# Expert down projection moved from fp32 matmuls to three fp16 high/low products, with weight and hidden splitting on the scalar and vector engines

A Trainium2 kernel in raw Bass, reviewed for correctness before it was run.

## The reference

~~~python
import jax
import jax.numpy as jnp
from jax import lax
import numpy as np
D_MODEL = 1024
BATCH = 1
SEQ = 256
DEPTH = 2
N_META = 16
M_HEADS = 4
M_DQK = 128
M_DV = D_MODEL // M_HEADS
CHUNK = 64
PAD_FRONT = CHUNK - N_META
CONV_WIDTH = D_MODEL
CONV_K = 3
N_GROUPS = 4
EXP_PER_GROUP = 4
N_EXPERTS = N_GROUPS * EXP_PER_GROUP
TOP_K = 2
D_EXPERT = 256
EPS = 1e-6
F_BIAS = 3.0
QK_W = M_HEADS * M_DQK
V_W = M_HEADS * M_DV
IN_WIDTHS = (QK_W, QK_W, V_W, M_HEADS, M_HEADS, V_W, CONV_WIDTH, CONV_WIDTH, CONV_WIDTH, CONV_WIDTH)
IN_TOTAL = sum(IN_WIDTHS)
kernel_name = 'hybrid_mlstm_shortconv_hmoe'
def rmsnorm(x, g):
    xf = x.astype(jnp.float32)
    y = xf * lax.rsqrt(jnp.mean(xf * xf, axis=-1, keepdims=True) + EPS)
    return (y * g.astype(jnp.float32)).astype(x.dtype)
def mlstm_chunkwise(q, k, v, ig, lf):
    Bsz, H, T, Dqk = q.shape
    Dv = v.shape[-1]
    nc = T // CHUNK
    def to_chunks(a):
        a = a.reshape((Bsz, H, nc, CHUNK) + a.shape[3:])
        return jnp.moveaxis(a, 2, 0)
    causal = jnp.tril(jnp.ones((CHUNK, CHUNK), dtype=bool))
    def step(carry, xs):
        C, n, m = carry
        qc, kc, vc, ic, fc = xs
        b = jnp.cumsum(fc, axis=-1)
        log_d = b[..., :, None] - b[..., None, :] + ic[..., None, :]
        log_d = jnp.where(causal, log_d, -jnp.inf)
        inter = b + m[..., None]
        m_t = jnp.maximum(inter, jnp.max(log_d, axis=-1))
        dmat = jnp.exp(log_d - m_t[..., None])
        s = jnp.einsum('bhtd,bhsd->bhts', qc, kc) * dmat
        e_inter = jnp.exp(inter - m_t)
        num = jnp.einsum('bhts,bhsv->bhtv', s, vc) + e_inter[..., None] * jnp.einsum('bhtd,bhdv->bhtv', qc, C)
        den = jnp.sum(s, axis=-1) + e_inter * jnp.einsum('bhtd,bhd->bht', qc, n)
        h = num / jnp.maximum(jnp.abs(den), jnp.exp(-m_t))[..., None]
        bL = b[..., -1]
        log_w = bL[..., None] - b + ic
        m_new = jnp.maximum(bL + m, jnp.max(log_w, axis=-1))
        w = jnp.exp(log_w - m_new[..., None])
        decay = jnp.exp(bL + m - m_new)
        C = decay[..., None, None] * C + jnp.einsum('bhs,bhsd,bhsv->bhdv', w, kc, vc)
        n = decay[..., None] * n + jnp.einsum('bhs,bhsd->bhd', w, kc)
        return (C, n, m_new), h
    init = (jnp.zeros((Bsz, H, Dqk, Dv), jnp.float32),
            jnp.zeros((Bsz, H, Dqk), jnp.float32),
            jnp.zeros((Bsz, H), jnp.float32))
    _, hs = lax.scan(step, init, (to_chunks(q), to_chunks(k), to_chunks(v), to_chunks(ig), to_chunks(lf)))
    return jnp.moveaxis(hs, 0, 2).reshape(Bsz, H, T, Dv)
def hybrid_mixer(h, w_in, b_if, conv_w, mh_gain, w_out):
    Bsz, L, _ = h.shape
    f32 = jnp.float32
    split_at = [int(s) for s in np.cumsum(IN_WIDTHS)[:-1]]
    q, k, v, ig, fg, g_m, cx, cb, cc, g_c = jnp.split(h @ w_in, split_at, axis=-1)
    def heads(a, d):
        return a.reshape(Bsz, L, M_HEADS, d).transpose(0, 2, 1, 3).astype(f32)
    q = heads(q, M_DQK) * (M_DQK ** -0.5)
    k = heads(k, M_DQK)
    v = heads(v, M_DV)
    ig = (ig.astype(f32) + b_if[:M_HEADS].astype(f32)).transpose(0, 2, 1)
    lf = jax.nn.log_sigmoid(fg.astype(f32) + b_if[M_HEADS:].astype(f32)).transpose(0, 2, 1)
    pad4 = ((0, 0), (0, 0), (PAD_FRONT, 0), (0, 0))
    pad3 = ((0, 0), (0, 0), (PAD_FRONT, 0))
    hm = mlstm_chunkwise(jnp.pad(q, pad4), jnp.pad(k, pad4), jnp.pad(v, pad4),
                         jnp.pad(ig, pad3, constant_values=-jnp.inf),
                         jnp.pad(lf, pad3))[:, :, PAD_FRONT:]
    hm = hm * lax.rsqrt(jnp.mean(hm * hm, axis=-1, keepdims=True) + EPS)
    hm = hm.transpose(0, 2, 1, 3).reshape(Bsz, L, V_W) * mh_gain.astype(f32)
    y_m = jax.nn.sigmoid(g_m.astype(f32)) * hm
    u = cc * cx
    up = jnp.pad(u, ((0, 0), (CONV_K - 1, 0), (0, 0)))
    conv = sum(conv_w[j] * up[:, j:j + L] for j in range(CONV_K))
    y_c = jax.nn.sigmoid(g_c) * (cb * conv)
    return (y_m.astype(h.dtype) + y_c) @ w_out
def hier_moe(h, w_group, b_group, w_router, b_router, w_gate, w_up, w_down):
    Bsz, L, D = h.shape
    f32 = jnp.float32
    t = h.reshape(-1, D)
    gl = (t @ w_group).astype(f32) + b_group.astype(f32)
    gp = jax.nn.softmax(gl, axis=-1)
    g_val, g_idx = lax.top_k(gp, 1)
    el = ((t @ w_router).astype(f32) + b_router.astype(f32)).reshape(-1, N_GROUPS, EXP_PER_GROUP)
    el_sel = jnp.take_along_axis(el, g_idx[:, :, None], axis=1)[:, 0]
    top_v, top_i = lax.top_k(el_sel, TOP_K)
    w = jax.nn.softmax(top_v, axis=-1) * g_val
    eid = g_idx * EXP_PER_GROUP + top_i
    gate = jnp.sum(jax.nn.one_hot(eid, N_EXPERTS, dtype=f32) * w[..., None], axis=1)
    hid = jax.nn.silu(jnp.einsum('nd,edf->nef', t, w_gate)) * jnp.einsum('nd,edf->nef', t, w_up)
    hid = hid * gate.astype(hid.dtype)[:, :, None]
    y = jnp.einsum('nef,efd->nd', hid, w_down)
    return y.reshape(Bsz, L, D)
def setup_inputs(seed: int = 0) -> dict:
    key = jax.random.key(seed)
    ks = jax.random.split(key, 18)
    def nrm(k, shape, scale):
        return jax.random.normal(k, shape, jnp.float32) * scale
    b_if = jnp.concatenate([nrm(ks[4], (DEPTH, M_HEADS), 0.1),
                            F_BIAS + nrm(ks[5], (DEPTH, M_HEADS), 0.5)], axis=-1)
    return {
        'x': nrm(ks[0], (BATCH, SEQ, D_MODEL), 1.0),
        'meta_tokens': nrm(ks[1], (N_META, D_MODEL), 1.0),
        'norm_mix': 1.0 + nrm(ks[2], (DEPTH, D_MODEL), 0.05),
        'w_in': nrm(ks[3], (DEPTH, D_MODEL, IN_TOTAL), D_MODEL ** -0.5),
        'b_if': b_if,
        'conv_w': nrm(ks[6], (DEPTH, CONV_K, CONV_WIDTH), CONV_K ** -0.5),
        'mh_gain': 1.0 + nrm(ks[7], (DEPTH, V_W), 0.05),
        'w_out': nrm(ks[8], (DEPTH, D_MODEL, D_MODEL), D_MODEL ** -0.5),
        'norm_ffn': 1.0 + nrm(ks[9], (DEPTH, D_MODEL), 0.05),
        'w_group': nrm(ks[10], (DEPTH, D_MODEL, N_GROUPS), D_MODEL ** -0.5),
        'b_group': nrm(ks[11], (DEPTH, N_GROUPS), 0.01),
        'w_router': nrm(ks[12], (DEPTH, D_MODEL, N_EXPERTS), D_MODEL ** -0.5),
        'b_router': nrm(ks[13], (DEPTH, N_EXPERTS), 0.01),
        'w_gate': nrm(ks[14], (DEPTH, N_EXPERTS, D_MODEL, D_EXPERT), D_MODEL ** -0.5),
        'w_up': nrm(ks[15], (DEPTH, N_EXPERTS, D_MODEL, D_EXPERT), D_MODEL ** -0.5),
        'w_down': nrm(ks[16], (DEPTH, N_EXPERTS, D_EXPERT, D_MODEL), D_EXPERT ** -0.5),
        'norm_final': 1.0 + nrm(ks[17], (D_MODEL,), 0.05),
    }
def reference(x, meta_tokens, norm_mix, w_in, b_if, conv_w, mh_gain, w_out, norm_ffn,
              w_group, b_group, w_router, b_router, w_gate, w_up, w_down, norm_final):
    Bsz = x.shape[0]
    meta = jnp.broadcast_to(meta_tokens[None], (Bsz, N_META, D_MODEL)).astype(x.dtype)
    h = jnp.concatenate([meta, x], axis=1)
    for l in range(DEPTH):
        h = h + hybrid_mixer(rmsnorm(h, norm_mix[l]), w_in[l], b_if[l], conv_w[l], mh_gain[l], w_out[l])
        h = h + hier_moe(rmsnorm(h, norm_ffn[l]), w_group[l], b_group[l], w_router[l], b_router[l],
                         w_gate[l], w_up[l], w_down[l])
    return rmsnorm(h, norm_final)[:, N_META:]
_drawn_inputs = setup_inputs
def setup_inputs(seed=0):
    import zlib
    import numpy as np
    out = dict(_drawn_inputs(seed))
    spreads = {}
    factors = {'b_router': 2.761}
    for name, (base, spread) in spreads.items():
        noise = np.random.default_rng([zlib.crc32(name.encode()), seed]).standard_normal(out[name].shape)
        drawn = base * np.exp(spread * noise) if base else spread * noise
        out[name] = jnp.asarray(drawn.astype(out[name].dtype))
    for name, factor in factors.items():
        out[name] = (out[name] * factor).astype(out[name].dtype)
    return out
~~~

## The kernel before

This version passed the check below.

Parts that the change does not touch are left out, as marked.

~~~python
from contextlib import ExitStack
import concourse.bass as bass
from concourse import mybir
F32 = mybir.dt.float32
F16 = mybir.dt.float16
BF16 = mybir.dt.bfloat16
ALU = mybir.AluOpType
ACT = mybir.ActivationFunctionType
AX = mybir.AxisListType
P = 128
DEPTH = 2
D = 1024
KT = D // P
N_META = 16
SEQ = 256
T = N_META + SEQ
HEADS = 4
DV = D // HEADS
EPS = 1e-6
CONV_K = 3
N_GROUPS, PER_GROUP = 4, 4
EXPERTS = N_GROUPS * PER_GROUP
D_EXPERT = 256
FT = D_EXPERT // P
W_SCALE = 64.0
UNSCALE = 1.0 / W_SCALE
FAR = 1e30
TT = 3
TP = TT * P
T_START = [0, P, 2 * P]
T_SIZE = [P, P, T - 2 * P]
R_START = [0, P, T - P]
CAUSAL_AT = [0, T, T + (T - P)]
CAUSAL_W = [T, T - P, T - 2 * P]
CAUSAL = sum(CAUSAL_W)
Q, K, V0, GM0, CX0, CC0, CB0, GC0, PER_HEAD = 0, 1, 2, 4, 6, 8, 10, 12, 14
DENSE = HEADS * PER_HEAD + KT
RING = 7
SLOTS = 64
PAIRS = EXPERTS // 2
QUADS = EXPERTS // 4
H_PARTS = 4
ROUNDS = (T + SLOTS - 1) // SLOTS
KP = KT // 2
GU_TILES = 2 * KP
PER_PAIR = GU_TILES + 2 * FT
MOE = PAIRS * PER_PAIR
C_MIX = 0
C_FFN = C_MIX + KT
C_GAIN = C_FFN + KT
C_CONV = C_GAIN + KT
C_GATE = C_CONV + CONV_K * KT
C_ROUTE = C_GATE + KT * 2 * HEADS
N_ROUTE = N_GROUPS + EXPERTS
C_BIF = C_ROUTE + KT * N_ROUTE
C_BROUTE = C_BIF + 1
C_ALL = C_BROUTE + N_ROUTE
F_ROW = 32
GROWS = F_ROW + HEADS
OPEN = 1
# ... lines 61 to 72 left out
def build(nc, h_in, params, norm_final, dense_w, moe_w, out):
    with ExitStack() as ctx:
        def sb(name, shape, dt=F32):
            return ctx.enter_context(nc.sbuf_tensor(name, shape, dt))
        def pb(name, shape, dt=F32):
            return ctx.enter_context(nc.psum_tensor(name, shape, dt))
        def sem(name):
            return ctx.enter_context(nc.semaphore(name))
# ... lines 81 to 146 left out
        fresh = sb("fresh", [P, TT])
        gate_q = sb("gate_q", [P, 2, TT, 4], F16)
        slot_gate = sb("slot_gate", [P, 2])
        xn_hi = w_hi[:, RING - TT:, :]
        xn_lo = w_lo[:, RING - TT:, :]
        def gu_slot(p, i):
            return m_raw[:, p * GU_TILES + i, :]
        def down_slot(p, i):
            return m_raw[:, 2 * GU_TILES + i, :] if p == 0 else raw[:, i, :]
        xg = x_parts[:, :, :, :].rearrange("p a k t -> p (a k t)").bitcast(F32)[:, 0:KT * 4 * SLOTS]\
            .rearrange("p (k s) -> p k s", k=KT)
        sg = sig_m[:, :, :].rearrange("p a t -> p (a t)")[:, 0:2 * D_EXPERT].rearrange("p (a f) -> p a f", a=2)
        hid = sig_c[:, :, :].rearrange("p a t -> p (a t)")[:, 0:2 * D_EXPERT].rearrange("p (a f) -> p a f", a=2)
        hid_t = scratch[:, 0:2 * FT * P].rearrange("p (a f s) -> p a f s", a=2, f=FT)
        RT_AT = 2 * FT * P
        PICK_AT = RT_AT + 12 * TT * EXPERTS
        rt = scratch[:, RT_AT:PICK_AT].rearrange("p (i t e) -> p i t e", i=12, t=TT)
        pick = scratch[:, PICK_AT:PICK_AT + TT * 2 * SLOTS].bitcast(F16).rearrange("p (t s) -> p t s", t=TT)
        back = v_flat[:, 0:T].bitcast(F16).rearrange("p (a t) -> p a t", a=2)
        ys_hi = y_hi[:, :, :].rearrange("p k t -> p (k t)")[:, 0:2 * D].rearrange("p (a d) -> p a d", a=2)
        ys_lo = y_lo[:, :, :].rearrange("p k t -> p (k t)")[:, 0:2 * D].rearrange("p (a d) -> p a d", a=2)
        acc = [pb(f"acc{i}", [P, 512]) for i in range(2)]
        b_s = pb("b_s", [P, 512])
        b_t = pb("b_t", [P, 512])
        num = pb("num", [P, TT, 512])
        misc = pb("misc", [P, 512])
        misc_h = misc[:, :].bitcast(F16)
        BACK_AT = 64
        h_loaded = [sem(f"h_loaded{i}") for i in range(H_PARTS)]
        prm_loaded = sem("prm_loaded")
        consts = sem("consts")
        zeroed = sem("zeroed")
        padded = sem("padded")
        raw_landed = [sem(f"raw_landed{i}") for i in range(RING)]
        hi_done = sem("hi_done")
        lo_done = sem("lo_done")
        tiles_done = sem("tiles_done")
        gu_landed = [[sem(f"gu_landed{p}_{i}") for i in range(GU_TILES)] for p in range(2)]
        down_landed = [[sem(f"down_landed{p}_{i}") for i in range(2 * FT)] for p in range(2)]
        gu_done = sem("gu_done")
        down_done = sem("down_done")
        prep_done = sem("prep_done")
        sq_ready = sem("sq_ready")
        ms_ready = sem("ms_ready")
        ln_ready = sem("ln_ready")
        ms_tok_ready = sem("ms_tok_ready")
        ms_tok_summed = sem("ms_tok_summed")
        rstd_tok_ready = sem("rstd_tok_ready")
        rstd_ready = sem("rstd_ready")
        x_ready = sem("x_ready")
        x_hi_ready = sem("x_hi_ready")
        x_lo_ready = sem("x_lo_ready")
        gates_ready = sem("gates_ready")
        gate_step = sem("gate_step")
# ... lines 201 to 243 left out
        rounds_ready = sem("rounds_ready")
        gate_q_ready = sem("gate_q_ready")
        pick_ready_q = sem("pick_ready_q")
        gathered = sem("gathered")
        xg_ready = sem("xg_ready")
        slots_ps = sem("slots_ps")
        slot_gate_ready = sem("slot_gate_ready")
        back_ready = sem("back_ready")
        sg_ready = sem("sg_ready")
        silu_ready = sem("silu_ready")
        hid_ready = sem("hid_ready")
        hid_turned = sem("hid_turned")
        hid_t_ready = sem("hid_t_ready")
        ys_hi_ready = sem("ys_hi_ready")
        ys_lo_ready = sem("ys_lo_ready")
        combined = sem("combined")
        h_added = sem("h_added")
        out_stored = sem("out_stored")
        wide = [[num[:, 0, :], num[:, 1, :], num[:, 2, :]], [b_s[:, :], b_t[:, :], acc[0][:, :]]]
        def y_ps(p, dh):
            return num[:, dh, :] if p == 0 else acc[dh][:, :]
        def rounds_before(eng, l):
            if eng is not nc.vector:
                eng.wait_ge(rounds_ready, OPEN + l)
            return eng.value_load(rounds_at[0:1, bass.ds(l, 1)], min_val=0, max_val=DEPTH * ROUNDS)
        arg_ps = [b_s, b_t, num[:, 1, :], num[:, 2, :]]
        block = ctx.enter_context(nc.Block())
        N_CONST = 12
        NORM_CONST = 2
        @block.sync
        def _(sp):
            for i in range(H_PARTS):
                ks = slice(i * KT // H_PARTS, (i + 1) * KT // H_PARTS)
                sp.dma_start(h_t[:, ks, :], h_in[:, ks, :]).then_inc(h_loaded[i], 16)
            sp.dma_start(prm_all[:, :, :], params).then_inc(prm_loaded, 16)
            sp.dma_start(fin_gain[:, :], norm_final).then_inc(prm_loaded, 16)
            def load_dense(l, n, slot):
                sp.wait_ge(lo_done, l * DENSE + n + 1)
                sp.dma_start(raw[:, slot, :], dense_w[l, n]).then_inc(raw_landed[slot], 16)
            def load_gu(l, q, qd, p):
                for i in range(GU_TILES):
                    sp.wait_ge(gu_done, (qd * 2 + p) * KP + i // 2 + 1)
                    sp.dma_start(gu_slot(p, i), moe_w[l, (q * 2 + p) * PER_PAIR + i]).then_inc(gu_landed[p][i], 16)
            def load_down(l, q, qd, p):
                for i in range(2 * FT):
                    sp.wait_ge(down_done, (qd * 2 + p) * FT + i // 2 + 1)
                    sp.dma_start(down_slot(p, i), moe_w[l, (q * 2 + p) * PER_PAIR + GU_TILES + i])\
                      .then_inc(down_landed[p][i], 16)
            def load_quad(l, q, qd):
                load_gu(l, q, qd, 0)
                load_gu(l, q, qd, 1)
                load_down(l, q, qd, 0)
                load_down(l, q, qd, 1)
            with sp.Fori(0, DEPTH) as l:
                first = rounds_before(sp, l)
                for n in range(RING):
                    if n == 0:
                        sp.wait_ge(down_done, 2 * FT + first * QUADS * 2 * FT)
                    load_dense(l, n, n)
                with sp.Fori(0, HEADS) as h:
                    for i in range(PER_HEAD):
                        load_dense(l, RING + h * PER_HEAD + i, i % RING)
                    with sp.If(h == 0):
                        load_gu(l, 0, first * QUADS, 0)
# ... lines 308 to 311 left out
                load_dense(l, DENSE - 1, (DENSE - 1) % RING)
                sp.wait_ge(lo_done, RING + (l + 1) * DENSE)
                load_down(l, 0, first * QUADS, 1)
                with sp.Fori(1, QUADS) as q:
# ... lines 316 to 321 left out
            for k in range(KT):
                sp.wait_ge(x_ready, DEPTH * KT + k + 1)
                sp.dma_start(out[:, k, :], norm_buf[:, k, N_META:]).then_inc(out_stored, 16)
            sp.wait_ge(out_stored, 16 * KT)
        @block.gpsimd
        def _(pool):
            pool.memset(mean[:, :], 1.0 / D).then_inc(consts, 1)
            pool.memset(eps[:, :], EPS).then_inc(consts, 1)
            pool.memset(ones[:, :], 1.0).then_inc(consts, 1)
            pool.memset(ident[:, :], 0.0).then_inc(zeroed, 1)
            pool.memset(ahead[:, :], 0.0).then_inc(zeroed, 1)
            pool.wait_ge(zeroed, 2)
            pool.affine_select(out=ident[:, :], in_=ident[:, :], compare_op=ALU.not_equal, fill=1.0,
                               base=0, pattern=[[-1, P]], channel_multiplier=1).then_inc(consts, 1)
            pool.wait_ge(consts, NORM_CONST + 2)
            pool.tensor_copy(ident_b[:, :], ident[:, :]).then_inc(consts, 1)
            for at, w in zip(CAUSAL_AT, CAUSAL_W):
                pool.affine_select(out=ahead[:, at:at + w], in_=ahead[:, at:at + w], compare_op=ALU.is_ge,
                                   fill=FAR, base=0, pattern=[[1, w]], channel_multiplier=-1).then_inc(consts, 1)
            pool.memset(half[:, :], -0.5).then_inc(consts, 1)
            pool.tensor_copy(ident_h[:, :], ident[:, :]).then_inc(consts, 1)
            pool.memset(one_h[:, :], 1.0).then_inc(zeroed, 1)
            pool.memset(fresh[:, :], 1.0).then_inc(zeroed, 1)
            pool.wait_ge(zeroed, 4)
            pool.affine_select(out=before[:, :], in_=one_h[:, :], compare_op=ALU.is_ge, fill=0.0,
                               base=-1, pattern=[[1, P]], channel_multiplier=-1).then_inc(consts, 1)
            pool.affine_select(out=fresh[:, TT - 1:TT], in_=fresh[:, TT - 1:TT], compare_op=ALU.is_ge, fill=0.0,
                               base=-(P - T_SIZE[TT - 1]), pattern=[[0, 1]], channel_multiplier=1)\
                .then_inc(consts, 1)
            with pool.Fori(0, DEPTH) as l:
                with pool.Fori(0, HEADS) as h:
# ... lines 353 to 358 left out
        def _(act):
            def hi_dense(l, n, slot, use):
                act.wait_ge(raw_landed[slot], (ring_use(l, use, slot) + 1) * 16)
                act.wait_ge(tiles_done, l * DENSE + n + 1)
                act.activation(w_hi[:, slot, :], raw[:, slot, :], ACT.Copy, scale=W_SCALE).then_inc(hi_done, 1)
            def squares(i, ready, base):
                act.preload_act_table_set("natural_log_exp_and_others")
# ... lines 366 to 369 left out
            def rms(i):
                act.wait_ge(ms_ready, i + 1)
                act.activation(rstd[:, :], misc[:, 0:T], ACT.Ln, bias=eps[:, 0:1]).then_inc(ln_ready, 1)
                act.wait_ge(ln_ready, i + 1)
                act.activation(rstd[:, :], rstd[:, :], ACT.Exp, scale=-0.5).then_inc(rstd_ready, 1)
            def norm_hi(l):
                for k in range(KT):
                    act.wait_ge(x_ready, l * KT + k + 1)
                    act.activation(x_hi[:, k, :], norm_buf[:, k, :], ACT.Copy).then_inc(x_hi_ready, 1)
                    if k == KT // 2 - 1:
                        hi_dense(l, 1, 1, 0)
                hi_dense(l, 2, 2, 0)
            def decays(l):
                act.wait_ge(a_col_ready, l + 1)
                for h in range(HEADS):
                    act.wait_ge(arg_ready, l * HEADS + h + 1)
                    for s in range(TT):
                        at, w = CAUSAL_AT[s], CAUSAL_W[s]
                        act.activation(decay[:, h, at:at + w], arg_ps[h][:, at:at + w], ACT.Exp,
                                       bias=a_col[:, s, h:h + 1], scale=-1.0).then_inc(decay_ready, 1)
            def head(l, h, first=False):
                hd = l * HEADS + h
                tile0 = l * DENSE + h * PER_HEAD
                for i in range(PER_HEAD):
# ... lines 394 to 398 left out
                    if i == V0 + 3:
                        act.wait_ge(v_turned, hd + 1)
                        act.activation(v_n[:, :, 0:DV], num[:, :, 0:DV], ACT.Copy).then_inc(v_n_ready, 1)
                    if i == CC0:
                        act.wait_ge(num_ready, hd + 1)
                        for t in range(TT):
                            act.activation(hm[:, t, :], num[:, t, 0:DV], ACT.Square,
                                           accum_out=ssq[:, t:t + 1]).then_inc(ssq_ready, 1)
                        act.activation(den[:, :], num[:, :, DV], ACT.Copy).then_inc(ssq_ready, 1)
                    if i == CB0:
                        act.wait_ge(f_ready, hd + 1)
                        for t in range(TT):
                            act.activation(hm[:, t, :], num[:, t, 0:DV], ACT.Copy,
                                           scale=stat[:, 5, t:t + 1]).then_inc(hm_ready, 1)
                    if i in (GM0, GM0 + 1, CX0, CX0 + 1, GC0, GC0 + 1):
                        act.wait_ge(tiles_done, RING + tile0 + i + 1)
                        if i == GM0:
                            act.wait_ge(ym_ready, OPEN + hd * 2)
                        if i == GC0:
                            act.wait_ge(y_ready, OPEN + hd)
                        dst, func, ready = {GM0: (sig_m, ACT.Sigmoid, sig_m_ready), CX0: (cx, ACT.Copy, cx_ready),
                                            GC0: (sig_c, ACT.Sigmoid, sig_c_ready)}[i - i % 2]
                        act.activation(dst[:, i % 2, :], acc[i % 2][:, 0:T], func, scale=UNSCALE)\
                           .then_inc(ready, 1)
            def take_gathered(qd, side, banks=None):
                for kp in (2 * side, 2 * side + 1):
                    act.wait_ge(gathered, qd * KP + kp + 1)
                    bank = [b_s, b_t][kp % 2] if banks is None else banks[:, kp % 2, :]
                    for j in range(2):
                        k = 2 * kp + j
                        ins = act.activation(xg[:, k, :], bank[:, j * 4 * SLOTS:(j + 1) * 4 * SLOTS], ACT.Copy,
                                             scale=prm[:, C_FFN + k:C_FFN + k + 1])
                    ins.then_inc(xg_ready, 1)
            act.wait_ge(consts, NORM_CONST)
            act.wait_ge(padded, 1)
            with act.Fori(0, DEPTH) as l:
                first = rounds_before(act, l)
                squares(l, h_added, first * QUADS * KT)
                hi_dense(l, 0, 0, 0)
                rms(l)
# ... lines 439 to 462 left out
                for side in range(2):
                    for t in range(TT):
                        act.activation(xn_hi[:, t, side * 512:(side + 1) * 512], wide[side][t], ACT.Copy,
                                       scale=rstd_tok[:, t:t + 1]).then_inc(xn_hi_ready, 1)
                act.wait_ge(exp_in_ready, l + 1)
                act.activation(small[:, 8:13, :], small[:, 0:5, :], ACT.Exp).then_inc(exp_ready, 1)
                act.preload_act_table(ACT.Sigmoid)
                take_gathered(first * QUADS, 0, num)
                take_gathered(first * QUADS, 1)
                last = rounds_before(act, l + 1)
                with act.Fori(first, last) as rd, act.Fori(0, QUADS) as q:
                    qd = rd * QUADS + q
                    for p in range(2):
                        pr = qd * 2 + p
                        act.wait_ge(gu_done, 2 * KP + (pr + 1) * KP)
                        act.activation(sg[:, p, :], acc[p][:, 0:D_EXPERT], ACT.Sigmoid).then_inc(sg_ready, 1)
                        act.wait_ge(hid_turned, pr + 1)
                        act.activation(hid_t[:, p, :, :],
                                       num[:, 2, p * FT * P:(p + 1) * FT * P].rearrange("p (f s) -> p f s", f=FT),
                                       ACT.Copy).then_inc(hid_t_ready, 1)
                    for p in range(2):
                        pr = qd * 2 + p
                        if p == 0:
                            with act.If(qd + 1 < last * QUADS):
                                take_gathered(qd + 1, 0)
                            act.wait_ge(combined, OPEN + qd * KT)
                        act.wait_ge(down_done, 2 * FT + (pr + 1) * FT)
                        for dh in range(2):
                            act.activation(ys_hi[:, p, dh * 512:(dh + 1) * 512], y_ps(p, dh), ACT.Copy)\
                               .then_inc(ys_hi_ready, 1)
                    with act.If(qd + 1 < last * QUADS):
                        take_gathered(qd + 1, 1)
            squares(DEPTH, h_added, rounds_before(act, DEPTH) * QUADS * KT)
            rms(DEPTH)
        PREP, GATE, HEAD, ROUTE = 6, 6, 14, 34
        @block.vector
        def _(dve):
            dve.memset(rounds_at[:, :], 0).then_inc(rounds_ready, OPEN)
            starts = ((h_added, KT), (lo_done, RING), (tiles_done, RING), (gu_done, 2 * KP), (down_done, 2 * FT),
                      (sig_c_ready, 2), (ym_ready, OPEN), (hm_ready, OPEN), (y_ready, OPEN), (combined, OPEN),
                      (back_ready, OPEN), (ys_lo_ready, OPEN))
            for n, (s, count) in enumerate(starts):
                dve.memset(opened[0:1, n:n + 1], 0.0).then_inc(s, count)
            init = Chain(dve, padded, 0, 11)
            init.step(dve.memset(v_t[:, :, :], 0.0))
            init.step(dve.memset(k_t[:, :], 0.0))
            init.step(dve.memset(s_w[:, :, :], 0.0))
            init.step(dve.memset(v_n[:, :, DV:DV + 1], 1.0))
            init.step(dve.memset(u[:, :, 0:CONV_K - 1], 0.0))
            init.step(dve.memset(a_floor[:, :], 1.0))
            init.step(dve.memset(gate_hi[:, :, :], 0.0))
# ... lines 514 to 520 left out
            for b in range(ROUNDS):
                dve.memset(limits[:, b:b + 1], float(b * SLOTS) if b else -1.0).then_inc(padded, 1)
            dve.memset(rounds_f[:, :], 0.0).then_inc(padded, 1)
            dve.wait_ge(padded, 11 + ROUNDS + 1)
            dve.wait_ge(prm_loaded, 32)
            dve.wait_ge(consts, N_CONST)
            def lo_dense(l, n, slot):
                dve.wait_ge(hi_done, l * DENSE + n + 1)
                dve.scalar_tensor_tensor(w_lo[:, slot, :], raw[:, slot, :], W_SCALE, w_hi[:, slot, :],
                                         ALU.mult, ALU.subtract).then_inc(lo_done, 1)
            def norm(i, gain, l=None):
                dve.wait_ge(rstd_ready, i + 1)
# ... lines 533 to 536 left out
                for k in range(KT):
                    dve.scalar_tensor_tensor(norm_buf[:, k, :], h_t[:, k, :], gain[:, k:k + 1], rstd[:, :],
                                             ALU.mult, ALU.mult).then_inc(x_ready, 1)
                    if l is not None and k:
                        low(k - 1)
                    if l is not None and k == KT // 2:
                        lo_dense(l, 0, 0)
                if l is not None:
                    low(KT - 1)
            def pick_g(l):
                g = Chain(dve, pick_step, l * TT, TT)
                for s in range(TT):
                    at, w = CAUSAL_AT[s], CAUSAL_W[s]
                    g.step(dve.tensor_copy(g_pick[:, 0, at:at + w], g_max[:, T_START[s]:T]))
                g.settle()
                for h in reversed(range(HEADS)):
                    dve.tensor_scalar(g_pick[:, h, :], g_pick[:, 0, :], ident[0:HEADS, h:h + 1], None, ALU.mult)\
                       .then_inc(pick_ready, 1)
                g.end()
            def fill_slots(l, qd, q):
                four = bass.ds(q * 4, 4)
                dve.wait_ge(pos_ready, qd + l + 1)
                dve.tensor_tensor(pick[:, :, :].rearrange("p t (e s) -> p t e s", e=4),
                                  place[:, :].unsqueeze(1).unsqueeze(1).broadcast_to([P, TT, 4, SLOTS]),
                                  pos1[:, :, four].unsqueeze(3).broadcast_to([P, TT, 4, SLOTS]), ALU.is_equal)\
                   .then_inc(pick_ready_q, 1)
                dve.wait_ge(pick_ready_q, qd + 1)
                dve.tensor_scalar(pos1[:, :, four], pos1[:, :, four], float(-SLOTS), None, ALU.add)\
                   .then_inc(pos_ready, 1)
            def fill_gates(qd, q):
                four = bass.ds(q * 4, 4)
                dve.tensor_scalar(gate_q[:, 0, :, :], gate_n[:, :, four], 1.0, None, ALU.mult)\
                   .then_inc(gate_q_ready, 1)
                dve.wait_ge(gate_q_ready, qd * 2 + 1)
                dve.tensor_tensor(gate_q[:, 1, :, :], gate_n[:, :, four], gate_q[:, 0, :, :], ALU.subtract)\
                   .then_inc(gate_q_ready, 1)
            dve.wait_ge(rounds_ready, OPEN)
            with dve.Fori(0, DEPTH) as l:
# ... lines 575 to 616 left out
                with dve.Fori(0, HEADS) as h:
# ... lines 618 to 620 left out
                    for i in range(PER_HEAD):
# ... lines 622 to 628 left out
                        if i in (Q, K, V0, V0 + 1, CC0, CC0 + 1, CB0, CB0 + 1):
                            dve.wait_ge(tiles_done, RING + tile0 + i + 1)
                        if i in (Q, K, V0, V0 + 1):
                            dst = {Q: q_t[:, :], K: k_t[:, 0:T], V0: v_t[:, 0, 0:T], V0 + 1: v_t[:, 1, 0:T]}[i]
                            dve.tensor_scalar(dst, b, UNSCALE, None, ALU.mult).then_inc(qkv_ready, 1)
                        if i == Q:
                            with dve.If(h == 0):
# ... lines 636 to 701 left out
                    dve.tensor_tensor(y_lo[:, bass.ds(h * 2, 2), :], ym[:, :, :], y_hi[:, bass.ds(h * 2, 2), :],
                                      ALU.subtract).then_inc(y_ready, 1)
                    c.end()
                for m in range(KT):
                    n = HEADS * PER_HEAD + m
                    if m + 2 < KT:
                        lo_dense(l, n + 2, (n + 2) % RING)
                    dve.wait_ge(tiles_done, RING + l * DENSE + n + 1)
                    dve.scalar_tensor_tensor(h_t[:, m, :], acc[n % 2][:, 0:T], UNSCALE, h_t[:, m, :],
                                             ALU.mult, ALU.add).then_inc(h_mixed, 1)
# ... lines 712 to 748 left out
                then(dve.tensor_tensor(small[:, 0:4, :].rearrange("p g t -> p t g"), gl, spread(col(14), N_GROUPS),
                                       ALU.subtract))
                dve.tensor_tensor(col(4), col(18), col(16), ALU.subtract).then_inc(exp_in_ready, 1)
                def xn_low(side):
                    for t in range(TT):
                        cols = slice(side * 512, (side + 1) * 512)
                        dve.wait_ge(xn_hi_ready, l * 2 * TT + side * TT + t + 1)
                        dve.scalar_tensor_tensor(xn_lo[:, t, cols], wide[side][t], rstd_tok[:, t:t + 1],
                                                 xn_hi[:, t, cols], ALU.mult, ALU.subtract).then_inc(xn_lo_ready, 1)
                xn_low(0)
                dve.wait_ge(pos_ps, l + 1)
# ... lines 760 to 782 left out
                with dve.Fori(first, last) as rd:
                    with dve.Fori(0, QUADS) as q:
                        qd = rd * QUADS + q
                        dve.wait_ge(slots_ps, qd + 1)
                        for e in range(2):
                            rows = slice(e * SLOTS, (e + 1) * SLOTS)
                            dve.tensor_copy(slot_gate[rows, :],
                                            misc[rows, 0:4].rearrange("p (a e) -> p a e", e=2)[:, :, e])\
                               .then_inc(slot_gate_ready, 1)
                        dve.tensor_copy(back[:, :, :],
                                        misc_h[:, BACK_AT:BACK_AT + 2 * T].rearrange("p (a t) -> p a t", a=2))\
                           .then_inc(back_ready, 1)
                        dve.wait_ge(slot_gate_ready, (qd + 1) * 2)
                        for p in range(2):
                            pr = qd * 2 + p
                            dve.wait_ge(sg_ready, pr + 1)
                            dve.tensor_tensor(sg[:, p, :], acc[p][:, 0:D_EXPERT], sg[:, p, :], ALU.mult)\
                               .then_inc(silu_ready, 1)
                            dve.wait_ge(silu_ready, pr + 1)
                            dve.scalar_tensor_tensor(hid[:, p, :], acc[p][:, D_EXPERT:], slot_gate[:, p:p + 1],
                                                     sg[:, p, :], ALU.mult, ALU.mult).then_inc(hid_ready, 1)
                        with dve.If(qd + 1 < last * QUADS):
                            fill_slots(l, qd + 1, (q + 1) % QUADS)
                            fill_gates(qd + 1, (q + 1) % QUADS)
                        for p in range(2):
                            for dh in range(2):
                                cols = slice(dh * 512, (dh + 1) * 512)
                                dve.wait_ge(ys_hi_ready, qd * 4 + p * 2 + dh + 1)
                                dve.tensor_tensor(ys_lo[:, p, cols], y_ps(p, dh), ys_hi[:, p, cols], ALU.subtract)\
                                   .then_inc(ys_lo_ready, 1)
                        dve.wait_ge(h_added, KT + qd * KT)
                        for m in range(KT):
                            dve.wait_ge(combined, OPEN + qd * KT + m + 1)
                            dve.tensor_tensor(h_t[:, m, :], num[:, (m + 2) % 3, 0:T], h_t[:, m, :], ALU.add)\
                               .then_inc(h_added, 1)
            norm(DEPTH, fin_gain)
        @block.tensor
        def _(pe):
            pe.wait_ge(consts, NORM_CONST)
            def mean_square(i, k):
                pe.wait_ge(sq_ready, i * KT + k + 1)
                mm = pe.matmul(misc[:, 0:T], mean[:, :], norm_buf[:, k, :], start=(k == 0), stop=(k == KT - 1))
# ... lines 825 to 830 left out
            def dense(l, n, slot, bank, rhi, rlo, ks=range(KT)):
                pe.wait_ge(lo_done, RING + l * DENSE + n + 1)
                for k in ks:
                    cols = slice(k * P, (k + 1) * P)
                    mm = three(acc[bank][:, 0:T], w_hi[:, slot, cols], w_lo[:, slot, cols], rhi[:, k, :], rlo[:, k, :],
                               k == 0, k == KT - 1)
                if ks.stop == KT:
                    mm.then_inc(tiles_done, 1)
            def decay_arguments(l):
                pe.wait_ge(floor_ready, l + 1)
# ... lines 841 to 865 left out
            def combine(qd, norm=None):
                for m in range(KT):
                    if m >= 3:
                        pe.wait_ge(h_added, KT + qd * KT + m - 2)
                    for p in range(2):
                        for part in (ys_hi, ys_lo):
# ... lines 872 to 879 left out
            def gather(qd, side, banks=None):
                if side == 0:
                    pe.wait_ge(pick_ready_q, qd + 1)
                for k in range(side * KT // 2, (side + 1) * KT // 2):
                    bank = [b_s, b_t][k // 2 % 2] if banks is None else banks[:, k // 2 % 2, :]
                    if k % 2 == 0 and k >= 4:
                        pe.wait_ge(xg_ready, qd * KP + k // 2 - 1)
                    for t in range(TT):
                        for part in (xn_hi, xn_lo):
# ... lines 889 to 894 left out
            def turn_slots(qd):
                pe.wait_ge(gate_q_ready, (qd + 1) * 2)
                pe.wait_ge(back_ready, OPEN + qd)
                for p in range(2):
                    cols = slice(p * 2 * SLOTS, (p + 1) * 2 * SLOTS)
                    for t in range(TT):
                        for part in range(2):
                            pe.matmul(misc[:, 2 * p:2 * p + 2], pick[:, t, cols], gate_q[:, part, t, 2 * p:2 * p + 2],
                                      start=(t == 0 and part == 0), stop=(t == TT - 1 and part == 1),
                                      skip_group_check=True)
                for p in range(2):
                    cols = slice(p * 2 * SLOTS, (p + 1) * 2 * SLOTS)
                    for t in reversed(range(TT)):
                        at = BACK_AT + p * T + R_START[t]
                        mm = pe.transpose(misc_h[:, at:at + P], pick[:, t, cols], ident_h[:, :])
                mm.then_inc(slots_ps, 1)
            def turn_hid(qd, p):
                pe.wait_ge(hid_ready, qd * 2 + p + 1)
                for f in range(FT):
                    mm = pe.transpose(num[:, 2, (p * FT + f) * P:(p * FT + f + 1) * P], hid[:, p, f * P:(f + 1) * P],
                                      ident[:, :])
                mm.then_inc(hid_turned, 1)
            def down(qd, p):
                pe.wait_ge(hid_t_ready, qd * 2 + p + 1)
                for f in range(FT):
                    for e in range(2):
                        pe.wait_ge(down_landed[p][f * 2 + e], (qd + 1) * 16)
                    for dh in range(2):
                        for e in range(2):
                            rows = slice(e * SLOTS, (e + 1) * SLOTS)
                            mm = pe.matmul(y_ps(p, dh)[rows, :], hid_t[:, p, f, rows],
                                           down_slot(p, f * 2 + e)[:, dh * 512:(dh + 1) * 512],
                                           start=(f == 0), stop=(f == FT - 1), skip_group_check=True)
                    mm.then_inc(down_done, 1)
            for k in range(KT):
                mean_square(0, k)
            pe.wait_ge(consts, N_CONST)
            pe.wait_ge(padded, 11 + ROUNDS + 1)
            with pe.Fori(0, DEPTH) as l:
                first = rounds_before(pe, l)
                pe.wait_ge(prep_done, (l + 1) * PREP)
                pe.wait_ge(rstd_ready, l + 1)
                for k in range(KT):
                    pe.wait_ge(x_lo_ready, l * KT + k + 1)
                    mm = three(misc[0:GROWS, 0:T], gate_hi[:, k, :], gate_lo[:, k, :], x_hi[:, k, :], x_lo[:, k, :],
                               k == 0, k == KT - 1)
                mm.then_inc(gates_ready, 1)
                with pe.Fori(0, HEADS) as h:
                    hd = l * HEADS + h
                    for i in range(PER_HEAD):
# ... lines 945 to 1018 left out
                with pe.Fori(first, last) as rd, pe.Fori(0, QUADS) as q:
                    qd = rd * QUADS + q
                    pe.wait_ge(xg_ready, (qd + 1) * KP)
                    pe.wait_ge(ys_lo_ready, OPEN + qd * 4)
                    for p in range(2):
                        for kp in range(KP):
                            if p == 1 and kp == 2:
                                pe.wait_ge(h_added, KT + qd * KT)
                                turn_hid(qd, 0)
                            for e in range(2):
                                pe.wait_ge(gu_landed[p][kp * 2 + e], (qd + 1) * 16)
                            for k in (2 * kp, 2 * kp + 1):
                                for e in range(2):
                                    at = (p * 2 + e) * SLOTS
                                    mm = pe.matmul(acc[p][e * SLOTS:(e + 1) * SLOTS, :], xg[:, k, at:at + SLOTS],
                                                   gu_slot(p, kp * 2 + e)[:, k % 2 * 512:(k % 2 + 1) * 512],
                                                   start=(k == 0), stop=(k == KT - 1))
                            mm.then_inc(gu_done, 1)
                    down(qd, 0)
                    turn_hid(qd, 1)
# ... lines 1039 to 1050 left out
def lay_out(x, meta_tokens, norm_mix, w_in, b_if, conv_w, mh_gain, w_out, norm_ffn,
# ... lines 1052 to 1074 left out
    moe_w = np.concatenate([gate_up, down], axis=2).reshape(DEPTH, MOE, P, D)
    def rows(w):
        return np.transpose(w.reshape(DEPTH, KT, P, -1), (0, 2, 1, 3)).reshape(DEPTH, P, -1)
    b_gates = np.zeros((DEPTH, P, 1), np.float32)
# ... lines 1079 to 1089 left out
def kernel(**inputs):
# ... lines 1091 to 1096 left out
    args = [nc.dram_tensor(name, a.shape, F32, kind="ExternalInput").ap() for name, a in arrays.items()]
    args.append(nc.dram_tensor("out_t", (P, KT, SEQ), F32, kind="ExternalOutput").ap())
# ... lines 1099 to 1103 left out
~~~

## The change

The down projection of each expert ran as fp32 matmuls. The new version splits the down weights, scaled by `W_SCALE`, and the transposed hidden activations into fp16 high and low parts, then sums three fp16 products in PSUM. The parts live in idle storage: `w_hi`/`w_lo` slots 0 to 3, `norm_flat`, `raw` slots 4 and 5, and the old `hid_t` area. The raw weight slot is released to the loader by `down_split` as soon as the split is done, and the factor 64 is taken out when `ys_hi` and `ys_lo` are formed.

~~~diff
--- before.py
+++ after.py
@@ -156,9 +156,14 @@
         xg = x_parts[:, :, :, :].rearrange("p a k t -> p (a k t)").bitcast(F32)[:, 0:KT * 4 * SLOTS]\
             .rearrange("p (k s) -> p k s", k=KT)
         sg = sig_m[:, :, :].rearrange("p a t -> p (a t)")[:, 0:2 * D_EXPERT].rearrange("p (a f) -> p a f", a=2)
         hid = sig_c[:, :, :].rearrange("p a t -> p (a t)")[:, 0:2 * D_EXPERT].rearrange("p (a f) -> p a f", a=2)
-        hid_t = scratch[:, 0:2 * FT * P].rearrange("p (a f s) -> p a f s", a=2, f=FT)
+        hid_hi, hid_lo = (scratch[:, i * FT * P:(i + 1) * FT * P].bitcast(F16)
+                          .rearrange("p (a f s) -> p a f s", a=2, f=FT) for i in range(2))
+        DOWN = 2 * FT
+        down_hi = [w_hi[:, 0:DOWN, :], norm_flat[:, 0:DOWN * D // 2].bitcast(F16).rearrange("p (i d) -> p i d", i=DOWN)]
+        down_lo = [w_lo[:, 0:DOWN, :], raw[:, DOWN:RING - 1, :].rearrange("p i d -> p (i d)").bitcast(F16)
+                   .rearrange("p (i d) -> p i d", i=DOWN)]
         RT_AT = 2 * FT * P
         PICK_AT = RT_AT + 12 * TT * EXPERTS
         rt = scratch[:, RT_AT:PICK_AT].rearrange("p (i t e) -> p i t e", i=12, t=TT)
         pick = scratch[:, PICK_AT:PICK_AT + TT * 2 * SLOTS].bitcast(F16).rearrange("p (t s) -> p t s", t=TT)
@@ -184,8 +189,10 @@
         gu_landed = [[sem(f"gu_landed{p}_{i}") for i in range(GU_TILES)] for p in range(2)]
         down_landed = [[sem(f"down_landed{p}_{i}") for i in range(2 * FT)] for p in range(2)]
         gu_done = sem("gu_done")
         down_done = sem("down_done")
+        down_hi_ready = sem("down_hi_ready")
+        down_split = sem("down_split")
         prep_done = sem("prep_done")
         sq_ready = sem("sq_ready")
         ms_ready = sem("ms_ready")
         ln_ready = sem("ln_ready")
@@ -252,9 +259,10 @@
         sg_ready = sem("sg_ready")
         silu_ready = sem("silu_ready")
         hid_ready = sem("hid_ready")
         hid_turned = sem("hid_turned")
-        hid_t_ready = sem("hid_t_ready")
+        hid_hi_ready = sem("hid_hi_ready")
+        hid_lo_ready = sem("hid_lo_ready")
         ys_hi_ready = sem("ys_hi_ready")
         ys_lo_ready = sem("ys_lo_ready")
         combined = sem("combined")
         h_added = sem("h_added")
@@ -285,9 +293,9 @@
                     sp.wait_ge(gu_done, (qd * 2 + p) * KP + i // 2 + 1)
                     sp.dma_start(gu_slot(p, i), moe_w[l, (q * 2 + p) * PER_PAIR + i]).then_inc(gu_landed[p][i], 16)
             def load_down(l, q, qd, p):
                 for i in range(2 * FT):
-                    sp.wait_ge(down_done, (qd * 2 + p) * FT + i // 2 + 1)
+                    sp.wait_ge(down_split, (qd * 2 + p) * DOWN + i + 1)
                     sp.dma_start(down_slot(p, i), moe_w[l, (q * 2 + p) * PER_PAIR + GU_TILES + i])\
                       .then_inc(down_landed[p][i], 16)
             def load_quad(l, q, qd):
                 load_gu(l, q, qd, 0)
@@ -419,8 +427,13 @@
                         dst, func, ready = {GM0: (sig_m, ACT.Sigmoid, sig_m_ready), CX0: (cx, ACT.Copy, cx_ready),
                                             GC0: (sig_c, ACT.Sigmoid, sig_c_ready)}[i - i % 2]
                         act.activation(dst[:, i % 2, :], acc[i % 2][:, 0:T], func, scale=UNSCALE)\
                            .then_inc(ready, 1)
+            def split_down(qd, p, i):
+                act.wait_ge(down_landed[p][i], (qd + 1) * 16)
+                act.wait_ge(down_done, (qd * 2 + p) * FT + i // 2 + 1)
+                act.activation(down_hi[p][:, i, :], down_slot(p, i), ACT.Copy, scale=W_SCALE)\
+                   .then_inc(down_hi_ready, 1)
             def take_gathered(qd, side, banks=None):
                 for kp in (2 * side, 2 * side + 1):
                     act.wait_ge(gathered, qd * KP + kp + 1)
                     bank = [b_s, b_t][kp % 2] if banks is None else banks[:, kp % 2, :]
@@ -473,23 +486,30 @@
                 with act.Fori(first, last) as rd, act.Fori(0, QUADS) as q:
                     qd = rd * QUADS + q
                     for p in range(2):
                         pr = qd * 2 + p
+                        if p == 0:
+                            for i in range(DOWN + DOWN // 2):
+                                split_down(qd, i // DOWN, i % DOWN)
                         act.wait_ge(gu_done, 2 * KP + (pr + 1) * KP)
                         act.activation(sg[:, p, :], acc[p][:, 0:D_EXPERT], ACT.Sigmoid).then_inc(sg_ready, 1)
+                        if p == 0:
+                            for i in range(DOWN // 2, DOWN):
+                                split_down(qd, 1, i)
                         act.wait_ge(hid_turned, pr + 1)
-                        act.activation(hid_t[:, p, :, :],
+                        act.activation(hid_hi[:, p, :, :],
                                        num[:, 2, p * FT * P:(p + 1) * FT * P].rearrange("p (f s) -> p f s", f=FT),
-                                       ACT.Copy).then_inc(hid_t_ready, 1)
+                                       ACT.Copy).then_inc(hid_hi_ready, 1)
                     for p in range(2):
                         pr = qd * 2 + p
                         if p == 0:
                             with act.If(qd + 1 < last * QUADS):
                                 take_gathered(qd + 1, 0)
                             act.wait_ge(combined, OPEN + qd * KT)
                         act.wait_ge(down_done, 2 * FT + (pr + 1) * FT)
                         for dh in range(2):
-                            act.activation(ys_hi[:, p, dh * 512:(dh + 1) * 512], y_ps(p, dh), ACT.Copy)\
+                            act.activation(ys_hi[:, p, dh * 512:(dh + 1) * 512], y_ps(p, dh), ACT.Copy,
+                                           scale=UNSCALE)\
                                .then_inc(ys_hi_ready, 1)
                     with act.If(qd + 1 < last * QUADS):
                         take_gathered(qd + 1, 1)
             squares(DEPTH, h_added, rounds_before(act, DEPTH) * QUADS * KT)
@@ -497,9 +517,9 @@
         PREP, GATE, HEAD, ROUTE = 6, 6, 14, 34
         @block.vector
         def _(dve):
             dve.memset(rounds_at[:, :], 0).then_inc(rounds_ready, OPEN)
-            starts = ((h_added, KT), (lo_done, RING), (tiles_done, RING), (gu_done, 2 * KP), (down_done, 2 * FT),
+            starts = ((h_added, KT), (lo_done, RING), (tiles_done, RING), (gu_done, 2 * KP), (down_done, 2 * FT), (down_split, 2 * DOWN),
                       (sig_c_ready, 2), (ym_ready, OPEN), (hm_ready, OPEN), (y_ready, OPEN), (combined, OPEN),
                       (back_ready, OPEN), (ys_lo_ready, OPEN))
             for n, (s, count) in enumerate(starts):
                 dve.memset(opened[0:1, n:n + 1], 0.0).then_inc(s, count)
@@ -552,8 +572,13 @@
                 for h in reversed(range(HEADS)):
                     dve.tensor_scalar(g_pick[:, h, :], g_pick[:, 0, :], ident[0:HEADS, h:h + 1], None, ALU.mult)\
                        .then_inc(pick_ready, 1)
                 g.end()
+            def split_down(qd, p, i):
+                number = qd * 2 * DOWN + p * DOWN + i
+                dve.wait_ge(down_hi_ready, number + 1)
+                dve.scalar_tensor_tensor(down_lo[p][:, i, :], down_slot(p, i), W_SCALE, down_hi[p][:, i, :],
+                                         ALU.mult, ALU.subtract).then_inc(down_split, 1)
             def fill_slots(l, qd, q):
                 four = bass.ds(q * 4, 4)
                 dve.wait_ge(pos_ready, qd + l + 1)
                 dve.tensor_tensor(pick[:, :, :].rearrange("p t (e s) -> p t e s", e=4),
@@ -792,24 +817,34 @@
                         dve.tensor_copy(back[:, :, :],
                                         misc_h[:, BACK_AT:BACK_AT + 2 * T].rearrange("p (a t) -> p a t", a=2))\
                            .then_inc(back_ready, 1)
                         dve.wait_ge(slot_gate_ready, (qd + 1) * 2)
+                        for i in range(DOWN + DOWN // 2):
+                            split_down(qd, i // DOWN, i % DOWN)
                         for p in range(2):
                             pr = qd * 2 + p
                             dve.wait_ge(sg_ready, pr + 1)
                             dve.tensor_tensor(sg[:, p, :], acc[p][:, 0:D_EXPERT], sg[:, p, :], ALU.mult)\
                                .then_inc(silu_ready, 1)
                             dve.wait_ge(silu_ready, pr + 1)
                             dve.scalar_tensor_tensor(hid[:, p, :], acc[p][:, D_EXPERT:], slot_gate[:, p:p + 1],
                                                      sg[:, p, :], ALU.mult, ALU.mult).then_inc(hid_ready, 1)
+                            if p == 0:
+                                for i in range(DOWN // 2, DOWN):
+                                    split_down(qd, 1, i)
+                            dve.wait_ge(hid_hi_ready, pr + 1)
+                            dve.tensor_tensor(hid_lo[:, p, :, :],
+                                              num[:, 2, p * FT * P:(p + 1) * FT * P].rearrange("p (f s) -> p f s", f=FT),
+                                              hid_hi[:, p, :, :], ALU.subtract).then_inc(hid_lo_ready, 1)
                         with dve.If(qd + 1 < last * QUADS):
                             fill_slots(l, qd + 1, (q + 1) % QUADS)
                             fill_gates(qd + 1, (q + 1) % QUADS)
                         for p in range(2):
                             for dh in range(2):
                                 cols = slice(dh * 512, (dh + 1) * 512)
                                 dve.wait_ge(ys_hi_ready, qd * 4 + p * 2 + dh + 1)
-                                dve.tensor_tensor(ys_lo[:, p, cols], y_ps(p, dh), ys_hi[:, p, cols], ALU.subtract)\
+                                dve.scalar_tensor_tensor(ys_lo[:, p, cols], y_ps(p, dh), UNSCALE, ys_hi[:, p, cols],
+                                                         ALU.mult, ALU.subtract)\
                                    .then_inc(ys_lo_ready, 1)
                         dve.wait_ge(h_added, KT + qd * KT)
                         for m in range(KT):
                             dve.wait_ge(combined, OPEN + qd * KT + m + 1)
@@ -914,23 +949,20 @@
                     mm = pe.transpose(num[:, 2, (p * FT + f) * P:(p * FT + f + 1) * P], hid[:, p, f * P:(f + 1) * P],
                                       ident[:, :])
                 mm.then_inc(hid_turned, 1)
             def down(qd, p):
-                pe.wait_ge(hid_t_ready, qd * 2 + p + 1)
+                pe.wait_ge(hid_lo_ready, qd * 2 + p + 1)
                 for f in range(FT):
-                    for e in range(2):
-                        pe.wait_ge(down_landed[p][f * 2 + e], (qd + 1) * 16)
+                    pe.wait_ge(down_split, 2 * DOWN + qd * 2 * DOWN + p * DOWN + (f + 1) * 2)
                     for dh in range(2):
-                        for e in range(2):
-                            rows = slice(e * SLOTS, (e + 1) * SLOTS)
-                            mm = pe.matmul(y_ps(p, dh)[rows, :], hid_t[:, p, f, rows],
-                                           down_slot(p, f * 2 + e)[:, dh * 512:(dh + 1) * 512],
-                                           start=(f == 0), stop=(f == FT - 1), skip_group_check=True)
+                        for part, (w, hid_part) in enumerate(((down_hi, hid_hi), (down_hi, hid_lo), (down_lo, hid_hi))):
+                            for e in range(2):
+                                rows = slice(e * SLOTS, (e + 1) * SLOTS)
+                                mm = pe.matmul(y_ps(p, dh)[rows, :], hid_part[:, p, f, rows],
+                                               w[p][:, f * 2 + e, dh * 512:(dh + 1) * 512],
+                                               start=(f == 0 and part == 0), stop=(f == FT - 1 and part == 2),
+                                               skip_group_check=True)
                     mm.then_inc(down_done, 1)
-            for k in range(KT):
-                mean_square(0, k)
-            pe.wait_ge(consts, N_CONST)
-            pe.wait_ge(padded, 11 + ROUNDS + 1)
             with pe.Fori(0, DEPTH) as l:
                 first = rounds_before(pe, l)
                 pe.wait_ge(prep_done, (l + 1) * PREP)
                 pe.wait_ge(rstd_ready, l + 1)
~~~

## The check

The check is the build for the chip, then a run in the instruction-level simulator with its race detector on. The run must end, and the outputs must be finite and agree with the reference within bounds. The ways it can end:

A. it passes
B. a data race: two accesses to the same memory (SBUF, PSUM or DRAM) that nothing orders, a PSUM bank conflict among them
C. a semaphore race: a wait that different increments can meet, or an increment or clear that is not ordered with a wait and can change what the wait sees
D. deadlock or hang: instructions wait on each other for ever, whether the build finds the cycle, the simulator stops, or the run times out
E. NaN or inf turns up in an output or on the way
F. wrong values: finite, but they differ from the reference by more than the check allows
G. a read of memory that was never written or still holds another tile's data, or an access out of bounds
H. the build refuses the kernel: no space, an operand or instruction that the hardware rules do not allow, or a check of the builder such as low-precision accumulation
I. the chip stops the program with an error

## The review, before the run

**Start of the tensor program: least trust.** The last hunk also removes four lines between `down` and the layer loop: `for k in range(KT): mean_square(0, k)`, `pe.wait_ge(consts, N_CONST)` and `pe.wait_ge(padded, 11 + ROUNDS + 1)`. No other hunk adds them back.

The two waits could be covered later, because PE waits for `prep_done` and `rstd_ready` before its first matmul. The `mean_square` calls produce a value, so their removal must be traced on each engine at l = 0.

- ACT runs `squares(0, ...)`, then `hi_dense(l, 0, 0, 0)`, then `rms(0)`. That opens with `act.wait_ge(ms_ready, i + 1)`, so it needs `ms_ready` >= 1.
- The sum that `rms` reads is `misc[:, 0:T]`, which the `mean_square` matmul writes. `ms_ready` is not among the semaphores opened by `starts`, so it begins at 0.
- PE now enters `pe.Fori(0, DEPTH)`, passes `rounds_before`, and waits for `prep_done` >= 6 and `rstd_ready` >= 1. `rstd_ready` is incremented only by the second activation in `rms`.
- DVE's `norm(0, ...)` waits for `rstd_ready` >= 1, so it never writes `norm_buf` or runs `lo_dense(l, 0, 0)`.
- SP issues the seven ring loads covered by the opening `lo_done` of `RING`. It then needs `lo_done` >= 8 and stops.

ACT waits for PE, PE waits for ACT, and DVE and SP wait behind them. The omitted parts of the PE loop cannot help for layer 0. Any `mean_square` there, such as through `combine(qd, norm)` for the next norm, lies behind the `rstd_ready` wait. The cycle closes before any MoE code runs.

**The new split, checked in case something fails earlier.**
- Sizes: `hid_hi` and `hid_lo` take 256 fp32 columns each, which is 512 fp16 = 2·2·128. They end at `RT_AT` = 512.
- `down_hi[1]` takes 2048 of the 2176 fp32 columns of `norm_buf`, assuming `norm_flat` is its flat view in the omitted lines.
- `down_lo[1]` takes `raw` slots 4 and 5, which is 4096 fp16. `down_slot(1, i)` uses slots 0 to 3, and `xn_hi`/`xn_lo` use `w` slots 4 to 6. There is no overlap.
- `down_split` opens at 8 and gains 8 per quad, in order, from DVE alone. SP waits for `(qd*2+p)*DOWN+i+1`, the previous use of the slot. PE waits for `2*DOWN + qd*2*DOWN + p*DOWN + (f+1)*2`. Both counts fit.
- Reuse of `down_hi` is held by ACT's `down_done` wait. `down_lo` inherits that through `down_hi_ready`.
- The next layer's `raw` loads wait for `down_done`, and `hi_dense` waits for `raw_landed`, so `w_hi` is not overwritten early.
- `num[:, 2]`: ACT reads after `hid_turned`, DVE after `hid_hi_ready`, PE's `down` after `hid_lo_ready`. `turn_hid(qd, 1)` waits for a `hid_ready` that DVE issues after its first `hid_lo`. No bank conflict appears.
- ACT and DVE split in matching order: six tiles, then the last two. The waits in SP's `load_gu` and `load_down` for a quad ask for counts of the previous quad. No new cycle arises there.
- Accumulation: `start` is set only on f = 0, part 0, and the two experts occupy separate partition quadrants. The PSUM page's bank-and-quadrant rule for clearing is respected.
- Numerics: weights times 64 fit fp16. The dropped low-by-low term is small, and `UNSCALE` is applied to both `ys` parts.
- Three more semaphores, no new SBUF or PSUM tensor, and ordinary fp16 operands give the build no evident reason to refuse.

No race is visible in the short prefix before the stall, since PE issues no matmul.

Chances: A 1%, B 1%, C 1%, D 93%, E 0.5%, F 0.5%, G 1%, H 1.5%, I 0.5%.

Forecast: D.

## The result

The version deadlocked.

~~~text
DeadlockException: Deadlock detected!
simulate(): machine quiescent with 10 timeline(s) still parked — deadlock:
  core 0 I-1220: parked on SemWait { wait: SyncWait { sync_type: semaphore, id: 179, ant_name: Some("var_ready"), wait_mode: sem_ge_reg, wait_value: None, wait_reg: Some("Pool_tmp_1217") }, receive_overhead_ns: 35 }
  core 0 I-1221: parked on DeviceAcquire { device: Engine { engine: Pool, component: WAIT_STAGE }, role: OTHER, parts: DeviceParts { mask: 65535, mode: 0 } }
  core 0 I-1313: parked on SemWait { wait: SyncWait { sync_type: semaphore, id: 148, ant_name: Some("ms_ready"), wait_mode: sem_ge_reg, wait_value: None, wait_reg: Some("Activation_tmp_1238") }, receive_overhead_ns: 8 }
  core 0 I-1315: parked on DeviceAcquire { device: Engine { engine: Activation, component: WAIT_STAGE }, role: OTHER, parts: DeviceParts { mask: 65535, mode: 0 } }
  core 0 I-2116: parked on SemWait { wait: SyncWait { sync_type: semaphore, id: 153, ant_name: Some("rstd_ready"), wait_mode: sem_ge_reg, wait_value: None, wait_reg: Some("DVE_tmp_2113") }, receive_overhead_ns: 7 }
  core 0 I-2117: parked on DeviceAcquire { device: Engine { engine: DVE, component: WAIT_STAGE }, role: OTHER, parts: DeviceParts { mask: 65535, mode: 0 } }
  core 0 I-4445: parked on SemWait { wait: SyncWait { sync_type: semaphore, id: 116, ant_name: Some("lo_done"), wait_mode: sem_ge_reg, wait_value: None, wait_reg: Some("SP_tmp_157") }, receive_overhead_ns: 0 }
  core 0 I-4563: parked on DeviceAcquire { device: Engine { engine: Activation, component: WAIT_STAGE }, role: OTHER, parts: DeviceParts { mask: 65535, mode: 0 } }
  core 0 I-4612: parked on DeviceAcquire { device: Engine { engine: DVE, component: WAIT_STAGE }, role: OTHER, parts: DeviceParts { mask: 65535, mode: 0 } }
  core 0 I-4663: parked on SemWait { wait: SyncWait { sync_type: semaphore, id: 153, ant_name: Some("rstd_ready"), wait_mode: sem_ge_reg, wait_value: None, wait_reg: Some("PE_tmp_3001") }, receive_overhead_ns: 12 }
  Core 0: ACT waits for PE, PE waits for ACT.
  The program has branches, so an instruction said to be still to come may never run.
  Core 0: ACT is stuck at I-1313 (Activation, kernel.py:380): ms_ready (Sem148) is 0 and must be >= 1. PE I-4407 (Matmult, kernel.py:859) would add 1, but comes 1049 instructions after I-4663, where PE is stuck.
  Core 0: PE is stuck at I-4663 (FusedRegOps, just before kernel.py:863): rstd_ready (Sem153) is 0 and must be >= 1. ACT I-1315 (Activation, kernel.py:382) would add 1, but comes 1 instruction after I-1313, where ACT is stuck; 1 more instruction would add to it.
[cut]
~~~

## The repair

A later version passed the same check. Against the failing version:

~~~diff
--- before.py
+++ after.py
@@ -956,18 +956,22 @@
                     for dh in range(2):
                         for part, (w, hid_part) in enumerate(((down_hi, hid_hi), (down_hi, hid_lo), (down_lo, hid_hi))):
                             for e in range(2):
                                 rows = slice(e * SLOTS, (e + 1) * SLOTS)
                                 mm = pe.matmul(y_ps(p, dh)[rows, :], hid_part[:, p, f, rows],
                                                w[p][:, f * 2 + e, dh * 512:(dh + 1) * 512],
                                                start=(f == 0 and part == 0), stop=(f == FT - 1 and part == 2),
                                                skip_group_check=True)
                     mm.then_inc(down_done, 1)
+            for k in range(KT):
+                mean_square(0, k)
+            pe.wait_ge(consts, N_CONST)
+            pe.wait_ge(padded, 11 + ROUNDS + 1)
             with pe.Fori(0, DEPTH) as l:
                 first = rounds_before(pe, l)
                 pe.wait_ge(prep_done, (l + 1) * PREP)
                 pe.wait_ge(rstd_ready, l + 1)
                 for k in range(KT):
                     pe.wait_ge(x_lo_ready, l * KT + k + 1)
                     mm = three(misc[0:GROWS, 0:T], gate_hi[:, k, :], gate_lo[:, k, :], x_hi[:, k, :], x_lo[:, k, :],
                                k == 0, k == KT - 1)
                 mm.then_inc(gates_ready, 1)
~~~

## Why

**The fault.** The last hunk of the change removes four lines that stood after `down` and before `with pe.Fori(0, DEPTH) as l:`. Two of them are `for k in range(KT):` and `mean_square(0, k)`. They were PE's only supply of the sum of squares for layer 0, and nothing in the diff replaces them.

**Code order on the two engines in the cycle, at l = 0.**

- ACT runs `squares(l, ...)`, `hi_dense(l, 0, 0, 0)` and then `rms(l)`. Inside `rms`, `act.wait_ge(ms_ready, i + 1)` comes first, then the `Ln`, then the `Exp` that ends in `.then_inc(rstd_ready, 1)`.
- PE now goes from `pe.wait_ge(consts, NORM_CONST)` straight into the layer loop. It passes `rounds_before` and waits at `pe.wait_ge(prep_done, (l + 1) * PREP)` and `pe.wait_ge(rstd_ready, l + 1)`. Every PE matmul comes after that wait.

PE therefore waits for an increment that ACT makes after its own wait. ACT waits for an increment that PE makes after its own wait. `ms_ready` is not in `starts`, so nothing opens it in advance.

**The tool message agrees line by line.** ACT is stuck at I-1313 because `ms_ready` "is 0 and must be >= 1". That threshold is `i + 1` with i = 0, the first call of `rms`.

PE is stuck because `rstd_ready` "is 0 and must be >= 1". ACT's I-1315 would raise it, and that lies one instruction after the place where ACT stands.

The instruction that would raise `ms_ready`, at kernel.py:859, comes 1049 instructions after PE's stop. The last hunk starts at old line 914 and new line 949, which puts that line 35 below its old place, so it is the matmul in `mean_square`. A call to `mean_square` therefore remains further on in the PE program, but it is behind the wait.

**The other engines follow.** DVE stands at `rstd_ready`, which matches the opening wait of `norm`. SP stands at `lo_done`. The loads for n = 0 to 6 need 1 to 7, which the opening count `RING` covers. The next load needs 8, and that increment comes from the `lo_dense` inside `norm`. Pool stands at `var_ready`. The lines for that semaphore are among those left out, but the tool names only ACT and PE as the cycle.

**The repair.** Its single hunk puts the four lines back. The `mean_square(0, k)` loop is the part that cures. PE again sums the squares into `misc` before the layer loop, `ms_ready` rises, ACT produces `rstd`, and both engines proceed.

This is a cure and does not merely silence the check. `rms` reads `misc[:, 0:T]`, so opening `ms_ready` by hand would have let ACT run on a sum that nobody had formed.

The other two restored lines, the waits on `consts` and `padded`, add no increment and cannot break this cycle. DVE already waits for the same two counts before its layer loop. Whether PE needs them as well is not run apart from the loop.

The repair leaves the whole fp16 split of the down projection as it was, and the later version passes. The split is therefore neither the cause nor a second fault that this check sees.

The evidence does not settle what Pool's `var_ready` wait is tied to, and the tool output is cut short.

## On a chip

The chip would hang too, since the cycle is in the kernel's own semaphore waits and `ms_ready` has no other supplier in time. The Trainium skill's "Debugging Trainium Hangs" lists an unsatisfiable set of semaphore waits among the causes of a kernel hang, and the run would end in an execution timeout. No chip run is shown.

## The review in hindsight

The review was right, and for the cause that the tool names. The deciding step was to read the tail of the last hunk as a deletion of work: "The `mean_square` calls produce a value, so their removal must be traced on each engine at l = 0." It then placed ACT's `ms_ready` wait before the `rstd_ready` increment, and PE's `rstd_ready` wait before any matmul.

It closed two escapes with code. `ms_ready` is not in `starts`, and any later `mean_square` lies behind PE's wait. The tool confirmed both: the value was 0, and the missing increment was 1049 instructions further on. Its figure for SP, seven loads and then a wait for 8, fits the parked `lo_done` wait.

It did not mention Pool, which was parked as well, but Pool has no part in the reported cycle. Its clearance of the fp16 split held as far as this check sees, since the repaired version passes with that code untouched.

## What to carry to other kernels

When a change rewrites a function, read the lines removed just below it as carefully as the new body, because a deleted start-up call may be the only early producer for a loop. For each removed call that increments a semaphore, find its first waiter and ask which increment now meets that wait on trip 0. A producer that survives later in the program does not help if it stands behind a wait that depends on the removed one. Do not mend such a hang by opening the semaphore in advance, because the data it announces would still be missing.
